# A change to a kernel

A Trainium2 kernel in raw Bass. Each change is traced through the code before it is run; then its result is given, and at the end why.

## The inputs

From the reference program:

~~~python
D_MODEL = 1024
BATCH = 1
SEQ = 256
DEPTH = 2
NORM_EPS = 1e-6
ROPE_THETA = 500000.0
A_HEADS = 4
A_HEAD_DIM = 64
A_WIDTH = A_HEADS * A_HEAD_DIM
A_DECAY_LORA = 64
A_ICLR_LORA = 64
A_GATE_LORA = 160
A_GN_EPS = 64e-5
A_SIZES = (A_WIDTH, A_WIDTH, A_WIDTH, A_DECAY_LORA, A_ICLR_LORA, A_GATE_LORA)
A_PROJ = sum(A_SIZES)
B_HEADS = 4
B_HEAD_DIM = 64
B_WIDTH = B_HEADS * B_HEAD_DIM
B_ROT_DIM = B_HEAD_DIM // 4
B_PATTERNS = ((128, 1), (512, 4), (2048, 16))
B_BLOCK = 128
B_PROJ = 3 * B_WIDTH
C_HEADS = 4
C_NOPE_DIM = 128
C_ROPE_DIM = 64
C_V_DIM = 128
C_Q_LORA = 256
C_KV_LORA = 128
C_WIDTH = C_HEADS * C_V_DIM
C_Q_BLOCK = 128
C_PROJ = C_Q_LORA + C_KV_LORA + C_ROPE_DIM
MIX_WIDTH = A_WIDTH + B_WIDTH + C_WIDTH
P_TOTAL = A_PROJ + B_PROJ + C_PROJ
D_FF = ((8 * D_MODEL + 767) // 768) * 256
HEAD_DIM = 64
MEM_HEADS = 4
MEM_WIDTH = MEM_HEADS * HEAD_DIM
SB_HEADS = (D_MODEL - MEM_WIDTH) // (2 * HEAD_DIM)
MOBA_HEADS = SB_HEADS
SB_WIDTH = SB_HEADS * HEAD_DIM
def setup_inputs(seed=0):
    out = dict(first_inputs(seed))
    for name, value in second_inputs(seed + 1).items():
        if name != "x":
            out[name + "_2"] = value
    return out
def setup_inputs(seed=0):
    import zlib
    import numpy as np
    out = dict(_drawn_inputs(seed))
    spreads = {}
    factors = {'attn_norm_g': 2.669,
     'a_decay_up': 5.286,
     'a_k_k': 7.391,
     'a_k_a': 5.259,
     'a_ln_w': 6.452,
     'a_ln_b': 5.55,
     'c_q_norm_g': 8.0,
     'c_kv_norm_g': 8.0,
     'final_norm_g': 2.668,
     'norm_g_2': 5.115,
     'mem_norm_g_2': 8.0,
     'final_norm_g_2': 2.797}
    for name, (base, spread) in spreads.items():
        noise = np.random.default_rng([zlib.crc32(name.encode()), seed]).standard_normal(out[name].shape)
        drawn = base * np.exp(spread * noise) if base else spread * noise
        out[name] = __import__('jax').numpy.asarray(drawn.astype(out[name].dtype))
    for name, factor in factors.items():
        out[name] = (out[name] * factor).astype(out[name].dtype)
    return out
~~~

## The kernel

This version passes the check below. Parts that the changes do not touch are left out, as marked.

~~~python
import math
from contextlib import ExitStack
import numpy as np
import concourse.bass as bass
from concourse import mybir
fp32 = mybir.dt.float32
f32r = mybir.dt.float32r
i32 = mybir.dt.int32
ALU = mybir.AluOpType
ACT = mybir.ActivationFunctionType
AX = mybir.AxisListType
T, D, DEPTH, P = 256, 1024, 2, 128
NT = T // P
KT = D // P
EPS = 1e-6
THETA = 500000.0
CHUNK = 2048
HD = 64
AW = 256
# ... lines 20 to 30 left out
C_OUT = 4
S_SBQ, S_SBK, S_MBQ, S_MBK, S_MEQ, S_GATE = 0, 3, 6, 9, 12, 14
N_PT2 = 22
C_MEM = 2
C_IN2 = 14
Q_G, Q_MU, Q_W0, Q_A0, Q_KK, Q_KA, Q_RK, Q_LW, Q_LB, Q_CQ, Q_CKV, Q_GF = 0, 8, 17, 19, 21, 23, 25, 27, 29, 31, 33, 34
N_PRM = 42
# ... lines 38 to 40 left out
    at = 0
# ... lines 42 to 50 left out
def constants():
    c = {array: np.zeros((P, w), np.float32) for array, w in WIDTH.items()}
    def put(name, a):
        array, at, w = CONSTS[name]
# ... lines 55 to 75 left out
    put("lev", np.concatenate(lev, 1))
    def rotation(dim, rot):
        r = np.zeros((P, P))
# ... lines 79 to 90 left out
    d0, d1 = np.zeros((P, P)), np.zeros((P, P))
    d0[:64, :64] = eye[:64, :64]
    d1[:64, 64:] = eye[:64, :64]
    put("dup", np.concatenate([d0, d1], 1))
    put("causal", np.concatenate([np.zeros((P, P)), np.where(col <= row, 0.0, NEG)], 1))
# ... lines 96 to 100 left out
    put("dil", np.concatenate([dilated(row, col), dilated(row + P, keys)], 1))
    past0, past1 = keys > row, (col > row)
    past = np.concatenate([past0, past1], 1)
# ... lines 104 to 106 left out
    inv = np.float32(THETA) ** (-np.arange(8, dtype=np.float32) * np.float32(2.0) / np.float32(16))
    ch = p % HD
    fr = np.where(ch < 16, inv[ch % 8], 0).astype(np.float32)
    ang = (fr[:, None] * np.arange(T, dtype=np.float32)[None, :]).astype(np.float32).astype(np.float64)
    put("cos2", np.cos(ang))
    put("sin2", np.sin(ang))
    fb = (1.0 / (THETA ** (np.arange(0, 16, 2) / 16))).astype(np.float32)
    fc = (1.0 / (THETA ** (np.arange(0, 64, 2) / 64))).astype(np.float32)
    put("freq", np.stack([np.where(ch < 16, fb[ch % 8], 0), fc[ch % 32]], 1))
    return c
class Chain:
    def __init__(self, eng, sem, own):
        self.eng, self.sem, self.own, self.count = eng, sem, own, {}
# ... lines 120 to 125 left out
        self.eng.wait_ge(self.sem(name), self.count[name])
    def __call__(self, ins, name=None):
# ... lines 128 to 160 stand in the diff
    return dram[(bass.ds(layer, 1), *index)].rearrange("a p n -> p (a n)")
class Kernel:
    def __init__(self, nc, ctx, io):
        self.nc, self.ctx, self.io = nc, ctx, io
        self.sems = {}
        self.X = self.sb("x_res", [P, NT, D])
# ... lines 167 to 172 stand in the diff
        self.cst_sb = {"both": self.sb("consts_both", [P, WIDTH["both"]])}
        self.banks = [ctx.enter_context(nc.psum_tensor(f"bank{i}", [P, 512], fp32)) for i in range(8)]
    def sb(self, name, shape, dt=fp32, c=None):
        return (c or self.ctx).enter_context(self.nc.sbuf_tensor(name, shape, dt))
    def sem(self, name):
        if name not in self.sems:
            self.sems[name] = self.ctx.enter_context(self.nc.semaphore(name))
        return self.sems[name]
    def cst(self, name):
        array, at, w = CONSTS[name]
        return self.cst_sb[array][:, at:at + w]
    def clear(self):
        with self.nc.Block() as block:
            @block.sync
# ... lines 187 to 213 stand in the diff
            self.nc.scalar.activation(scratch, src[:, t, :], ACT.Square, bias=self.cst("zero"),
                                      accum_out=self.SS[:, n + t:n + t + 1]).then_inc(self.sem(tag + "squares"), 1)
# ... lines 216 to 235 left out
    def mm_channel(self, pe, st, i, bank, HI, LO, tag=None):
        TE = self.nc.tensor
        hi, lo = (x.rearrange("p (k j c) -> p k j c", k=KT, j=2) for x in st.slot(i))
        for j in range(2):
            o = bank[:, j * T:(j + 1) * T]
            for k in range(KT):
                if tag is not None and j == 0:
                    pe.wait_ge(self.sem(tag + "h_lo"), k + 1)
                TE.matmul(o, hi[:, k, j, :], HI[:, k, :], start=(k == 0), stop=False)
                TE.matmul(o, hi[:, k, j, :], LO[:, k, :], start=False, stop=False)
                last = TE.matmul(o, lo[:, k, j, :], HI[:, k, :], start=False, stop=(k == KT - 1))
        last.then_inc(st.chunk_used, 1)
    def mm_token(self, pe, st, i, outs, ks, HI, LO, first, final, tag=None):
        TE = self.nc.tensor
        hi, lo = st.slot(i)
# ... lines 251 to 253 left out
        if tag is not None:
            steps.sort(key=lambda step: step[2])
        for t, n, x in steps:
            o, k, tt = outs[t][n], ks[x], slice(t * P, (t + 1) * P)
            if tag is not None:
                pe.wait_ge(self.sem(tag + "h_lo"), k + 1)
            at = slice(x * cols + n * w, x * cols + (n + 1) * w)
            TE.matmul(o, HI[:, k, tt], hi[:, at], start=(first and x == 0), stop=False)
            TE.matmul(o, HI[:, k, tt], lo[:, at], start=False, stop=False)
            last = TE.matmul(o, LO[:, k, tt], hi[:, at], start=False, stop=(final and x == len(ks) - 1))
        last.then_inc(st.chunk_used, 1)
class Attention:
    def __init__(self, K, c, tag, groups):
        self.K, self.groups = K, groups
        self.PR = K.sb("probs_" + tag, [P, NT, 4, T], c=c)
        self.PRT = K.sb("probsT_" + tag, [P, 4, 2 * T], c=c)
        self.NM = K.sb("neg_max_" + tag, [P, NT, 4], c=c)
        self.SU = K.sb("exp_sum_" + tag, [P, NT, 4], c=c)
# ... lines 272 to 280 left out
    def softmax_max(self, dve, ch, g, kt, scale, bias):
        V, nh = self.K.nc.vector, self.groups[g]
        for t in range(NT):
            n, i = kt[t], nh // 2
            dve.wait_ge(self.K.sem("scores"), NT * g + t + 1)
            for b in range(2):
                src = self.K.banks[(6 if t == 0 else 4) + b][:, 0:i * n].rearrange("p (i n) -> p i n", i=i)
                dst = self.PR[:, t, b:nh:2, 0:n]
                if bias is None:
                    ch.post(V.tensor_scalar(dst, src, scale, None, ALU.mult))
                else:
                    row = bias[t].rearrange("p (i n) -> p i n", i=1).to_broadcast([P, i, n])
                    ch.post(V.scalar_tensor_tensor(dst, src, scale, row, ALU.mult, ALU.add))
            ch.sync()
            V.tensor_reduce(self.NM[:, t, 0:nh], self.PR[:, t, 0:nh, 0:n], AX.X, ALU.max,
# ... lines 296 to 313 left out
    def transpose(self, pe, g, kt):
        full = kt[0] == T
        for x in range(self.groups[g]):
            if x == 0:
                pe.wait_ge(self.K.sem("probs"), NT * (g + 1))
            for s in range(NT):
                for t in range(NT):
                    if s * P < kt[t]:
                        at = s * T + (t * P if s == 0 or full else 0)
                        last = self.K.nc.tensor.transpose(
                            self.K.banks[4 + x][:, at:at + P], self.PR[:, t, x, s * P:(s + 1) * P],
                            self.K.cst("ident"))
            last.then_inc(self.K.sem("probs_T"), 1)
    def copy_T(self, act, g, kt):
        w = kt[0] + kt[1]
        for x in range(self.groups[g]):
            act.wait_ge(self.K.sem("probs_T"), self.before(g) + x + 1)
            self.K.nc.scalar.activation(self.PRT[:, x, 0:w], self.K.banks[4 + x][:, 0:w],
                                        ACT.Copy).then_inc(self.K.sem("probs_T_sb"), 1)
# ... lines 333 to 341 left out
def block_setup(K):
    nc, io, sem, RT = K.nc, K.io, K.sem, K.RT
    V = nc.vector
# ... lines 345 to 350 stand in the diff
            def _(sp):
                sp.dma_start(K.cst_sb["both"][:, :], io["consts_both"]).then_inc(sem("consts_in"), 16)
# ... lines 353 to 359 stand in the diff
                dve.wait_ge(sem("freq_in"), 16)
# ... lines 361 to 363 left out
                c2 = float(np.float32(int((2 * math.pi - c1) * 2 ** 21) / 2 ** 21))
                c3 = 2 * math.pi - c1 - c2
                magic = 1.5 * 2.0 ** 23
                pi = float(np.nextafter(np.float32(math.pi), np.float32(0)))
                for f in range(2):
# ... lines 369 to 375 left out
                    ch(V.tensor_scalar(r[:, :], ang[:, :], math.pi / 2, None, ALU.add))
# ... lines 377 to 384 stand in the diff
                act.wait_ge(sem("tables"), 1)
        K.clear()
def block_mix1(K, layer):
    nc, io, sem, cst, banks = K.nc, K.io, K.sem, K.cst, K.banks
    V, S, TE, G = nc.vector, nc.scalar, nc.tensor, nc.gpsimd
# ... lines 390 to 398 stand in the diff
        WUKV = SML[:, 2304:3328]
        PJ = K.sb("proj", [P, N_PT, T], c=c)
        DV = K.sb("dil_v", [P, NT, 256], c=c)
        at = Attention(K, c, "1", [4, 4])
# ... lines 403 to 438 left out
        prm = lambda q, i=0: PRM[:, q + i:q + i + 1]
        unit = lambda t, h: 4 * t + h
        def rope(src, rot, f, dst, ch, name):
            ch.post(V.tensor_tensor(R1[:, :, :], src, RT[:, 2 * f:2 * f + 1, :].to_broadcast([P, 2, T]), ALU.mult))
            ch(V.tensor_tensor(R2[:, :, :], two(rot), RT[:, 2 * f + 1:2 * f + 2, :].to_broadcast([P, 2, T]), ALU.mult))
            ch(V.tensor_tensor(dst, R1[:, :, :], R2[:, :, :], ALU.add), name)
        def token_mix(dve, ch, q):
            tiles = [t for t in (2 * q, 2 * q + 1) if t <= T_MISC]
            n, a = len(tiles), tiles[0]
            ch.post(V.tensor_tensor(DS[:, 0:n, 1:T], PJ[:, a:a + n, 0:T - 1], PJ[:, a:a + n, 1:T], ALU.subtract))
            ch(V.tensor_scalar(DS[:, 0:n, 0:1], PJ[:, a:a + n, 0:1], -1.0, None, ALU.mult))
            for x, t in enumerate(tiles):
                ch.post(V.scalar_tensor_tensor(PJ[:, t, :], DS[:, x, :], prm(Q_MU, t), PJ[:, t, :],
# ... lines 452 to 775 left out
        def attention_pe(pe):
# ... lines 777 to 816 left out
            for n, src in enumerate((CQR, CKR)):
                pe.wait_ge(sem("lat_sb"), 3 + n)
                TE.matmul(banks[4 + n][:, :], cst("rotc"), src, start=True, stop=True).then_inc(sem("lat_turned"), 1)
# ... lines 820 to 838 left out
        def attention_dve(dve, ch):
# ... lines 840 to 854 left out
            for j, q in enumerate((Q_CKV, Q_CQ, Q_CQ + 1)):
                ch.post(V.scalar_tensor_tensor(CN[:, j, :], PJ[:, T_CKV + j, :], prm(q), R1[:, min(j, 1), :],
# ... lines 857 to 859 left out
            for n, src in enumerate((CQR, CKR)):
                dve.wait_ge(sem("lat_turned"), n + 1)
                rope(src, banks[4 + n][:, :], 1, src, ch, "lat_roped")
# ... lines 863 to 869 left out
            for i in range(2):
                dve.wait_ge(sem("yc_hi"), i + 1)
                ch(V.tensor_tensor(LO[:, 4 + 2 * i:6 + 2 * i, :], two(banks[4 + i][:, :]),
                                   HI[:, 4 + 2 * i:6 + 2 * i, :].bitcast(fp32), ALU.subtract), "yc_lo")
        def attention_act(act):
# ... lines 875 to 881 left out
            S.activation(HI[:, 2:4, :], two(banks[4][:, :]), ACT.Copy).then_inc(sem("yb_hi"), 1)
# ... lines 883 to 890 left out
            for n, (dst, bank) in enumerate(outs):
                act.wait_ge(sem("lat_out"), n + 1)
                src = banks[bank][:, :] if n >= 6 else two(banks[bank][:, :])
                S.activation(dst, src, ACT.Copy).then_inc(sem("lat_sb"), 1)
# ... lines 895 to 902 left out
            for i in range(2):
                S.activation(HI[:, 4 + 2 * i:6 + 2 * i, :], two(banks[4 + i][:, :]), ACT.Copy).then_inc(sem("yc_hi"), 1)
# ... lines 905 to 917 stand in the diff
                for q in range(C_IN1):
# ... lines 919 to 924 left out
                    if q < C_IN1 - 1:
                        K.mm_channel(pe, st, q, bank, HI, LO, None if q else "")
                    else:
                        K.mm_token(pe, st, q, [[bank[:, 0:256]], [bank[:, 256:512]]], range(KT), HI, LO, True, True)
# ... lines 929 to 936 left out
                for q in range(C_OUT):
                    n, half_k = q // 2, q % 2
                    st.arrived(pe, C_IN1 + q)
                    K.mm_token(pe, st, C_IN1 + q, [[banks[2 * n + t][:, :]] for t in range(NT)],
                               range(4 * half_k, 4 * half_k + 4), HI, LO, half_k == 0, half_k == 1)
# ... lines 942 to 950 stand in the diff
                    if q == C_IN1 - 1:
                        act.wait_ge(st.chunk_used, q + 1)
                        for t in range(NT):
                            S.activation(DV[:, t, :], banks[4 + q % 4][:, t * T:(t + 1) * T], ACT.Copy,
                                         scale=K.RS[:, t:t + 1]).then_inc(sem("v_projected"), 1)
                    st.split_hi(act, q + 2)
# ... lines 957 to 960 left out
                    pass
# ... lines 962 to 973 stand in the diff
                K.rms_row(dve, "", banks[0], K.RSB[:, :])
                for q in range(C_IN1):
                    if q < C_IN1 - 1:
                        dve.wait_ge(st.chunk_used, q + 1)
# ... lines 978 to 981 left out
                    st.split_lo(dve, q + 2)
# ... lines 983 to 987 left out
                for q in range(C_IN1 + 2, N):
# ... lines 989 to 994 stand in the diff
            @block.gpsimd
# ... lines 996 to 999 left out
def block_ffn(K, layer):
    nc, io, sem, cst, banks = K.nc, K.io, K.sem, K.cst, K.banks
# ... lines 1002 to 1009 stand in the diff
        SIL = K.sb("silu", [P, NT, 512], c=c)
# ... lines 1011 to 1013 left out
        for w in FBLOCKS:
            for _ in range(2):
                m = KT * w // CHUNK
                units.append((n, m, w))
# ... lines 1018 to 1023 stand in the diff
        def transposes(pe, b):
            pe.wait_ge(sem("up_used"), NT * (b + 1))
            w = FBLOCKS[b]
            for q in range(w // T):
                if b:
                    pe.wait_ge(sem("gated_lo"), 2 * (b - 1) + q + 1)
                for j in range(2):
                    for t in range(NT):
                        last = TE.transpose(banks[6 + q][:, j * T + t * P:j * T + (t + 1) * P],
# ... lines 1033 to 1048 stand in the diff
                        pe.wait_ge(sem("up_used" if (s - 3) % 2 else "gate_used"), NT * ((s - 3) // 2 + 1))
                    outs = [[bk[:, 0:w]] for bk in pair(s)]
                    for q in range(m):
                        st.arrived(pe, a + q)
                        K.mm_token(pe, st, a + q, outs, range(q * KT // m, (q + 1) * KT // m), HI, LO, q == 0, q == m - 1,
# ... lines 1054 to 1066 left out
            def hi_T(act, b):
                for q in range(FBLOCKS[b] // T):
                    n = 2 * b + q
                    act.wait_ge(sem("gated_T"), n + 1)
                    S.activation(GHI[:, 4 * b + 2 * q:4 * b + 2 * q + 2, :], two(banks[6 + q][:, :]),
                                 ACT.Copy).then_inc(sem("gated_hi"), 1)
            def lo_T(dve, b):
                for q in range(FBLOCKS[b] // T):
                    dve.wait_ge(sem("gated_hi"), 2 * b + q + 1)
                    k = slice(4 * b + 2 * q, 4 * b + 2 * q + 2)
                    V.tensor_tensor(GLO[:, k, :], two(banks[6 + q][:, :]), GHI[:, k, :].bitcast(fp32),
# ... lines 1078 to 1086 stand in the diff
                    b, up = s // 2, s % 2
                    for q in range(m):
                        if q == m - 1:
                            act.wait_ge(st.chunk_used, a + m)
# ... lines 1091 to 1097 left out
                        if a + q + 3 < N:
                            st.split_hi(act, a + q + 3)
                    if not up and b:
                        hi_T(act, b - 1)
# ... lines 1102 to 1113 stand in the diff
                    b, up = s // 2, s % 2
                    for q in range(m):
                        if q == m - 1:
                            if up:
                                dve.wait_ge(sem("gate_used"), NT * (b + 1))
                                dve.wait_ge(st.chunk_used, a + m)
# ... lines 1120 to 1124 left out
                        if a + q + 3 < N:
                            st.split_lo(dve, a + q + 3)
                    if not up and b:
                        lo_T(dve, b - 1)
# ... lines 1129 to 1134 stand in the diff
                        xs = K.X[:, t, n * 512:(n + 1) * 512]
                        ch(V.tensor_tensor(xs, xs, banks[2 * t + n][:, :], ALU.add))
        K.clear()
def block_final(K, gain, out=None):
    nc, sem, X = K.nc, K.sem, K.X
    with ExitStack() as c:
        GB = K.sb("final_g_" + gain, [P, D], c=c)
        XS = K.sb("final_squares_" + gain, [P, D], c=c)
        with nc.Block() as block:
            @block.sync
            def _(sp):
                sp.dma_start(GB[:, :], K.io[gain]).then_inc(sem("gain_in"), 16)
                if out is not None:
                    sp.wait_ge(sem("final"), NT)
                    sp.dma_start(out.rearrange("b (t p) d -> p (b t) d", p=P), X[:, :, :]).then_inc(sem("stored"), 16)
                    sp.wait_ge(sem("stored"), 16)
            @block.scalar
            def _(act):
                K.rms(act, "", X, XS[:, :])
            @block.vector
            def _(dve):
                K.rms_inverse(dve, "")
                dve.wait_ge(sem("gain_in"), 16)
                for t in range(NT):
                    nc.vector.scalar_tensor_tensor(X[:, t, :], X[:, t, :], K.RS[:, t:t + 1], GB[:, :], ALU.mult,
                                                   ALU.mult).then_inc(sem("final"), 1)
        K.clear()
def block_mix2(K, layer):
    nc, io, sem, cst, banks = K.nc, K.io, K.sem, K.cst, K.banks
    V, S, TE, G = nc.vector, nc.scalar, nc.tensor, nc.gpsimd
    HI, LO = K.HI, K.LO
    N = C_MEM + C_IN2 + C_OUT
    MEM0, OUT0 = C_IN2, C_IN2 + C_MEM
# ... lines 1168 to 1175 stand in the diff
        MRS = K.sb("mem_rs_row", [P, T], c=c)
        spread = lambda row: row[:, :].rearrange("p (j t) -> p j t", j=1).to_broadcast([P, 2, T])
        MHI = K.sb("mem_hi", [P, KT, T], f32r, c)
        MLO = K.sb("mem_lo", [P, KT, T], f32r, c)
        MK = K.sb("mem_k", [P, 2, T], c=c)
        MV = K.sb("mem_v", [P, NT, 256], c=c)
        PJ = K.sb("proj2", [P, N_PT2, T], c=c)
        PV = K.sb("proj2_v", [P, 3, NT, 256], c=c)
        at = Attention(K, c, "2", [4, 2, 4])
# ... lines 1185 to 1193 left out
        rows = lambda x: slice(64 * (x % 2), 64 * (x % 2) + 64)
# ... lines 1195 to 1220 left out
        def stick_act(act):
            ch = Chain(act, sem, "act_step")
            sc = HD ** -0.5
            for h in range(6):
                act.wait_ge(sem("sb_s"), h + 1)
                ch.post(S.activation(ZS[:, h, :], banks[h % 4][:, 0:384], ACT.Copy, scale=sc), "sb_z")
# ... lines 1227 to 1248 left out
        def out_dve(dve, ch, bank, tile, n):
            w = slice(tile, tile + n)
            src = bank[:, 0:n * T].rearrange("p (j t) -> p j t", j=n)
            ch(V.tensor_tensor(MX[:, 0:n, :], src, GT[:, w, :], ALU.mult))
            ch(V.tensor_copy(HI[:, w, :], MX[:, 0:n, :]))
            ch(V.tensor_tensor(LO[:, w, :], MX[:, 0:n, :], HI[:, w, :].bitcast(fp32), ALU.subtract), "mixed_out")
# ... lines 1255 to 1279 left out
        def soft_dve(dve, ch):
            for i in range(3):
                dve.wait_ge(sem("turned"), i + 1)
                src = PJ[:, S_MBQ + 2 * i:S_MBQ + 2 * i + 2, :]
                tab = lambda n: cst(n).rearrange("p (j t) -> p j t", j=1).to_broadcast([P, 2, T])
                ch.post(V.tensor_tensor(R1[:, :, :], src, tab("cos2"), ALU.mult))
                ch(V.tensor_tensor(R2[:, :, :], two(banks[4 + i][:, :]), tab("sin2"), ALU.mult))
                ch(V.tensor_tensor(src, R1[:, :, :], R2[:, :, :], ALU.add), "roped")
# ... lines 1288 to 1298 left out
            return q < NCH or q == MEM0
# ... lines 1300 to 1312 stand in the diff
                for q in range(OUT0):
# ... lines 1314 to 1320 left out
                    if q == 6:
                        pe.wait_ge(sem("mem_in"), 16)
                        pe.wait_ge(sem("rs_row"), 1)
                        K.norm_transpose(pe, "mem_", MEM)
                    if q == 10:
                        pe.wait_ge(sem("mem_h_lo"), KT)
                        K.rms_spread(pe, "mem_", DG, banks[0])
                    bank = banks[4 + q % 4]
                    h, l = (MHI, MLO) if q >= MEM0 else (HI, LO)
                    if channel_major(q):
                        K.mm_channel(pe, st, q, bank, h, l, None if q else "")
                    else:
                        K.mm_token(pe, st, q, [[bank[:, 0:256]], [bank[:, 256:512]]], range(KT), h, l, True, True)
# ... lines 1334 to 1337 left out
                for q in range(C_OUT):
                    n, half_k = q // 2, q % 2
                    st.arrived(pe, OUT0 + q)
                    K.mm_token(pe, st, OUT0 + q, [[banks[2 * n + t][:, :]] for t in range(NT)],
# ... lines 1342 to 1350 stand in the diff
                    if q == 3:
                        act.wait_ge(sem("mem_in"), 16)
                        K.rms(act, "mem_", MEM, XN[:, :], NT)
                    if q == 6:
                        K.norm_hi(act, "mem_", PRM[:, KT:2 * KT], MHI)
                    if not channel_major(q):
                        act.wait_ge(st.chunk_used, q + 1)
                        act.wait_ge(sem("mem_rs"), 1)
                        for t in range(NT):
                            n = t if q < MEM0 else NT + t
                            dst = PV[:, q - NCH, t, :] if q < MEM0 else MV[:, t, :]
                            S.activation(dst, banks[4 + q % 4][:, t * T:(t + 1) * T], ACT.Copy,
                                         scale=K.RS[:, n:n + 1]).then_inc(sem("v_projected"), 1)
                    st.split_hi(act, q + 2)
# ... lines 1365 to 1367 left out
                stick_act(act)
# ... lines 1369 to 1380 stand in the diff
                K.rms_row(dve, "", banks[0], K.RSB[:, :])
                for q in range(OUT0):
                    if channel_major(q):
                        dve.wait_ge(st.chunk_used, q + 1)
# ... lines 1385 to 1387 left out
                    st.split_lo(dve, q + 2)
# ... lines 1389 to 1391 left out
                    if q == 6:
                        K.norm_lo(dve, "mem_", PRM[:, KT:2 * KT], MHI, MLO)
# ... lines 1394 to 1399 left out
                for q in range(OUT0 + 2, N):
# ... lines 1401 to 1406 stand in the diff
            @block.gpsimd
# ... lines 1408 to 1411 left out
def program(nc, io, out, stop=None):
    with ExitStack() as ctx:
        K = Kernel(nc, ctx, io)
        block_setup(K)
        with nc.Fori(0, DEPTH) as layer:
            block_mix1(K, layer)
            if stop != "mix1":
                block_ffn(K, layer)
        if stop in ("mix1", "stack1"):
            return block_final(K, "gain1", out)
        block_final(K, "gain1")
        with nc.Fori(0, DEPTH) as layer:
            block_mix2(K, layer)
# ... lines 1425 to 1428 left out
def flat_chunks(parts):
    return np.ascontiguousarray(np.stack([p.reshape(DEPTH, P, CHUNK) for p in parts], 1), dtype=np.float32)
# ... lines 1431 to 1433 left out
def columns(v):
    return v.reshape(DEPTH, -1, P).transpose(0, 2, 1)
def layout(a):
# ... lines 1437 to 1439 left out
    w = np.concatenate([w, np.zeros((DEPTH, D, 1), np.float32)], 2)
    pad = w.shape[2] - 1
    A, B, C = 0, 1056, 1824
    cols = np.concatenate([
# ... lines 1444 to 1448 left out
    io = {"w_mix1": flat_chunks(parts)}
    gate, up = (tiles_k(a[n], r(FF)) for n in ("ffn_w_gate", "ffn_w_up"))
    down = tiles_k(a["ffn_w_down"], r(D))
    parts, at = [], 0
    for wd in FBLOCKS:
        m = KT * wd // CHUNK
        for x in (gate, up):
            parts += [x[:, :, q * KT // m:(q + 1) * KT // m, at:at + wd] for q in range(m)]
        at += wd
    parts += [down[:, :, 2 * q:2 * q + 2, :] for q in range(FK // 2)]
    io["w_ffn"] = flat_chunks(parts)
    mu = np.zeros((DEPTH, 9 * P), np.float32)
    m = a["a_mu"]
    mu[:, 0:1024] = m[:, np.concatenate([768 + r(128), 896 + r(128), 256 + r(256), r(256), 512 + r(256)])]
    mu[:, 1024 + 64:1024 + 96] = m[:, 1024:1056]
    prm = [a["attn_norm_g"], mu, a["a_w0"], a["a_a0"], a["a_k_k"], a["a_k_a"], a["a_r_k"].reshape(DEPTH, AW),
           a["a_ln_w"], a["a_ln_b"], a["c_q_norm_g"], a["c_kv_norm_g"], a["ffn_norm_g"]]
    io["prm"] = np.ascontiguousarray(np.concatenate([columns(p) for p in prm], 2))
    small = np.zeros((DEPTH, P, N_SMALL), np.float32)
# ... lines 1468 to 1472 left out
    uq = np.concatenate([(head * 192 + r(128)[None]).ravel(), (head * 192 + 128 + r(64)[None]).ravel()])
    small[:, :, 768:2304] = tiles_k(a["c_w_uq"], uq).reshape(DEPTH, P, 1536)
    ukv = np.concatenate([(head * 256 + r(128)[None]).ravel(), (head * 256 + 128 + r(128)[None]).ravel()])
# ... lines 1476 to 1479 left out
    cols = np.concatenate([0 * s + r(s), 1 * s + r(s), 4 * s + r(s), 5 * s + r(s), 8 * s + r(256),
                           3 * s + r(s), 7 * s + r(s), 8 * s + 256 + r(256), 2 * s + r(s), 6 * s + r(s)])
# ... lines 1482 to 1488 stand in the diff
    for n, v in (("gain1", "final_norm_g"), ("gain2", "final_norm_g_2")):
        io[n] = np.ascontiguousarray(np.broadcast_to(a[v], (P, D)))
# ... lines 1491 to 1493 left out
def kernel(**inputs):
# ... lines 1495 to 1498 left out
    io = {n: nc.dram_tensor(f"in_{n}", a.shape, mybir.dt.from_np(a.dtype), kind="ExternalInput").ap()
# ... lines 1500 to 1504 left out
~~~

## The check

Each version is built for the chip and then run in the instruction-level simulator with its race detector on. The run must end, and the outputs must be finite and agree with the reference within bounds. A version can fail by a data race, a semaphore race, a deadlock, NaN or inf, wrong values, a read of memory that it has not written, or a refusal by the build. The simulator fills memory that was never written with NaN and refuses most reads of bytes that still belong to an earlier tile. The race detector takes semaphore waits and drains, with what follows from them, as order. Queue order serves between TensorE's matmuls and transposes, except in the row-tile case below; on another engine it does not order a compute instruction's write after an earlier compute instruction's read, whatever the distance. It also counts as data races, when nothing orders them, two engines on one PSUM bank and 32-partition quadrant, reads included; two matmuls from different row tiles of one tiling mode into one bank and quadrant; and two Pool instructions in which different Q7 cores both read or both write the same 16 partitions, the cores being counted from each operand's start partition. A wait on an engine's compute instruction covers its earlier compute instructions. Most reads of SBUF or PSUM bytes last written under another tensor's name are refused, padding included.

## Change 1, to the kernel above

~~~diff
--- before.py
+++ after.py
@@ -128,33 +128,57 @@
         self.post(ins, name)
         self.sync(name)
 class Stream:
-    def __init__(self, nc, ctx, sem, tag, raw, split):
-        self.nc, self.RAW, self.SPL = nc, raw, split
-        self.raw = ctx.enter_context(nc.sbuf_tensor(f"w_raw_{tag}", [P, raw, CHUNK], fp32))
-        self.hi = ctx.enter_context(nc.sbuf_tensor(f"w_hi_{tag}", [P, split, CHUNK], f32r))
-        self.lo = ctx.enter_context(nc.sbuf_tensor(f"w_lo_{tag}", [P, split, CHUNK], f32r))
-        self.chunk_in = [sem(f"chunk_in{i}") for i in range(raw)]
-        self.hi_ready, self.lo_ready, self.chunk_used = sem("hi_ready"), sem("lo_ready"), sem("chunk_used")
+    def __init__(self, K, raw, split):
+        self.nc, self.raw, self.split = K.nc, raw, split
+        self.RAW, self.SPL = len(raw), len(split)
+        self.chunk_in = [K.sem(f"chunk_in{i}") for i in range(self.RAW)]
+        self.hi_ready, self.lo_ready, self.chunk_used = K.sem("hi_ready"), K.sem("lo_ready"), K.sem("chunk_used")
     def load(self, sp, i, src):
-        if i >= self.RAW:
-            sp.wait_ge(self.hi_ready, i - self.RAW + 1)
-            sp.wait_ge(self.lo_ready, i - self.RAW + 1)
-        sp.dma_start(self.raw[:, i % self.RAW, :], src).then_inc(self.chunk_in[i % self.RAW], 16)
+        if i >= self.RAW and i > self.RAW:
+            sp.wait_ge(self.hi_ready, i - self.RAW)
+            sp.wait_ge(self.lo_ready, i - self.RAW)
+        sp.dma_start(self.raw[i % self.RAW], src).then_inc(self.chunk_in[i % self.RAW], 16)
     def split_hi(self, act, i):
-        act.wait_ge(self.chunk_in[i % self.RAW], 16 * (i // self.RAW + 1))
+        loads = i // self.RAW + (i % self.RAW >= 2)
+        if loads:
+            act.wait_ge(self.chunk_in[i % self.RAW], 16 * loads)
         if i >= self.SPL:
             act.wait_ge(self.chunk_used, i - self.SPL + 1)
-        self.nc.scalar.activation(self.hi[:, i % self.SPL, :], self.raw[:, i % self.RAW, :],
-                                  ACT.Copy).then_inc(self.hi_ready, 1)
+        self.hi_part(self.raw[i % self.RAW], self.split[i % self.SPL]).then_inc(self.hi_ready, 1)
     def split_lo(self, dve, i):
-        dve.wait_ge(self.hi_ready, i + 1)
-        self.nc.vector.tensor_tensor(self.lo[:, i % self.SPL, :], self.raw[:, i % self.RAW, :],
-                                     self.hi[:, i % self.SPL, :].bitcast(fp32),
-                                     ALU.subtract).then_inc(self.lo_ready, 1)
+        dve.wait_ge(self.hi_ready, i)
+        self.lo_part(self.raw[i % self.RAW], self.split[i % self.SPL]).then_inc(self.lo_ready, 1)
+    def hi_part(self, raw, split):
+        return self.nc.scalar.activation(split[0], raw, ACT.Copy)
+    def lo_part(self, raw, split):
+        return self.nc.vector.tensor_tensor(split[1], raw, split[0].bitcast(fp32), ALU.subtract)
     def arrived(self, pe, i):
-        pe.wait_ge(self.lo_ready, i + 1)
+        if i:
+            pe.wait_ge(self.lo_ready, i)
     def slot(self, i):
-        return self.hi[:, i % self.SPL, :], self.lo[:, i % self.SPL, :]
+        return self.split[i % self.SPL]
+class Ahead:
+    def __init__(self, K, st, n, raw, split):
+        self.K, self.st, self.n, self.raw, self.split = K, st, n, raw, split
+    def load(self, sp, src):
+        st = self.st
+        for x in range(2):
+            last = max([i for i in range(self.n) if st.raw[i % st.RAW] is self.raw[x]], default=0)
+            if last:
+                sp.wait_ge(st.hi_ready, last)
+                sp.wait_ge(st.lo_ready, last)
+            sp.dma_start(self.raw[x], src[x]).then_inc(self.K.sem("ahead_in"), 16)
+            sp.wait_ge(self.K.sem("ahead_in"), 16 * (x + 1))
+    def split_hi(self, act):
+        st = self.st
+        act.wait_ge(self.K.sem("ahead_in"), 16)
+        last = max([i for i in range(self.n) if st.split[i % st.SPL] is self.split], default=None)
+        if last is not None:
+            act.wait_ge(st.chunk_used, last + 1)
+        st.hi_part(self.raw[0], self.split).then_inc(self.K.sem("ahead_hi"), 1)
+    def split_lo(self, dve):
+        dve.wait_ge(self.K.sem("ahead_hi"), 1)
+        self.st.lo_part(self.raw[0], self.split)
 def two(ap):
     return ap.rearrange("p (j t) -> p j t", j=2)
 def row_of(dram, layer, *index):
@@ -167,6 +191,11 @@
         self.RT = self.sb("rope_tables", [P, 4, T])
         self.HI = self.sb("act_hi", [P, KT, T], f32r)
         self.LO = self.sb("act_lo", [P, KT, T], f32r)
+        self.PRM = self.sb("prm", [P, N_PRM])
+        raw = self.sb("w_raw", [P, 2, CHUNK])
+        hi, lo = self.sb("w_hi", [P, 2, CHUNK], f32r), self.sb("w_lo", [P, 2, CHUNK], f32r)
+        self.raw = [raw[:, i, :] for i in range(2)]
+        self.split = [(hi[:, i, :], lo[:, i, :]) for i in range(2)]
         self.SS = self.sb("norm_ss", [P, 2 * NT])
         self.RS = self.sb("norm_rs", [P, 2 * NT])
         self.RSB = self.sb("norm_rs_row", [P, T])
@@ -187,27 +216,27 @@
             def _(sp):
                 numbers = [s.num for s in self.sems.values()]
                 sp.sem_clear(range(min(numbers), max(numbers) + 1))
-    def norm_transpose(self, pe, tag, src):
+    def norm_transpose(self, pe, tag, src, b=0):
         for k in range(KT):
             for t in range(NT):
                 at = (k % 2) * T + t * P
-                last = self.nc.tensor.transpose(self.banks[k // 2][:, at:at + P],
+                last = self.nc.tensor.transpose(self.banks[b + k // 2][:, at:at + P],
                                                 src[:, t, k * P:(k + 1) * P], self.cst("ident"))
             if k % 2:
                 last.then_inc(self.sem(tag + "transposed"), 1)
-    def norm_hi(self, act, tag, g, HI):
+    def norm_hi(self, act, tag, g, HI, b=0):
         for k in range(KT):
             if k % 2 == 0:
                 act.wait_ge(self.sem(tag + "transposed"), k // 2 + 1)
-            self.nc.scalar.activation(HI[:, k, :], self.banks[k // 2][:, (k % 2) * T:(k % 2 + 1) * T],
+            self.nc.scalar.activation(HI[:, k, :], self.banks[b + k // 2][:, (k % 2) * T:(k % 2 + 1) * T],
                                       ACT.Identity, bias=self.cst("zero"),
                                       scale=g[:, k:k + 1]).then_inc(self.sem(tag + "h_hi"), 1)
-    def norm_lo(self, dve, tag, g, HI, LO):
+    def norm_lo(self, dve, tag, g, HI, LO, b=0):
         for k in range(KT):
             if k % 2 == 0:
                 dve.wait_ge(self.sem(tag + "h_hi"), k + 2)
             self.nc.vector.scalar_tensor_tensor(
-                LO[:, k, :], self.banks[k // 2][:, (k % 2) * T:(k % 2 + 1) * T], g[:, k:k + 1],
+                LO[:, k, :], self.banks[b + k // 2][:, (k % 2) * T:(k % 2 + 1) * T], g[:, k:k + 1],
                 HI[:, k, :].bitcast(fp32), ALU.mult, ALU.subtract).then_inc(self.sem(tag + "h_lo"), 1)
     def rms(self, act, tag, src, scratch, n=0):
         for t in range(NT):
@@ -345,6 +374,7 @@
     with ExitStack() as c:
         K.cst_sb["first"] = K.sb("freq_consts", [P, WIDTH["first"]], c=c)
         POSI = K.sb("pos_i", [P, T], i32, c)
+        ahead = Ahead(K, Stream(K, K.raw, K.split), 0, K.raw, K.split[0])
         pos, ang, turns, r = (K.sb(f"rope_{n}", [P, T], c=c) for n in ("pos", "ang", "turns", "r"))
         with nc.Block() as block:
             @block.sync
@@ -353,7 +383,10 @@
                 sp.dma_start(K.cst_sb["first"][:, :], io["consts_first"]).then_inc(sem("freq_in"), 16)
                 sp.dma_start(POSI[:, :], io["positions"]).then_inc(sem("pos_in"), 16)
                 sp.dma_start(K.X[:, :, :], io["x"].rearrange("b (t p) d -> p (b t) d", p=P)).then_inc(sem("x_in"), 16)
+                sp.dma_start(K.PRM[:, :], io["prm"][0]).then_inc(sem("prm_in"), 16)
+                ahead.load(sp, [io["w_mix1"][0, i] for i in range(2)])
                 sp.wait_ge(sem("x_in"), 16)
+                sp.wait_ge(sem("prm_in"), 16)
             @block.vector
             def _(dve):
                 ch = Chain(dve, sem, "dve_step")
@@ -377,8 +410,10 @@
                     ch(V.tensor_scalar(turns[:, :], r[:, :], pi, -2 * math.pi, ALU.is_gt, ALU.mult))
                     ch(V.tensor_tensor(r[:, :], r[:, :], turns[:, :], ALU.add))
                     ch(V.tensor_scalar(RT[:, 2 * f, :], r[:, :], pi, -pi, ALU.min, ALU.max), "angles")
+                ahead.split_lo(dve)
             @block.scalar
             def _(act):
+                ahead.split_hi(act)
                 act.wait_ge(sem("angles"), 2)
                 act.wait_ge(sem("consts_in"), 16)
                 nc.scalar.activation(RT[:, :, :], RT[:, :, :], ACT.Sin, bias=K.cst("zero")).then_inc(sem("tables"), 1)
@@ -390,9 +425,10 @@
     HI, LO, RT = K.HI, K.LO, K.RT
     with ExitStack() as c:
         K.cst_sb["first"] = K.sb("consts_first", [P, WIDTH["first"]], c=c)
-        st = Stream(nc, c, sem, "mix1", 2, 2)
+        st = Stream(K, K.raw, K.split)
         N = C_IN1 + C_OUT
-        PRM = K.sb("prm", [P, N_PRM], c=c)
+        ahead = Ahead(K, st, N, K.raw[::-1], K.split[1])
+        PRM = K.PRM
         SML = K.sb("small_w", [P, N_SMALL], c=c)
         UP = SML[:, 0:768].rearrange("p (a c) -> p a c", a=3)
         WUQ = SML[:, 768:2304].rearrange("p (k c) -> p k c", k=2)
@@ -905,13 +941,12 @@
         with nc.Block() as block:
             @block.sync
             def _(sp):
-                sp.dma_start(PRM[:, :], row_of(io["prm"], layer, slice(None), slice(None))).then_inc(sem("prm_in"), 16)
-                st.load(sp, 0, row_of(io["w_mix1"], layer, 0, slice(None), slice(None)))
-                st.load(sp, 1, row_of(io["w_mix1"], layer, 1, slice(None), slice(None)))
+                st.load(sp, 2, row_of(io["w_mix1"], layer, 2, slice(None), slice(None)))
                 sp.dma_start(K.cst_sb["first"][:, :], io["consts_first"]).then_inc(sem("consts_in"), 16)
                 sp.dma_start(SML[:, :], row_of(io["small"], layer, slice(None), slice(None))).then_inc(sem("small_in"), 16)
-                for i in range(2, N):
+                for i in range(3, N):
                     st.load(sp, i, row_of(io["w_mix1"], layer, i, slice(None), slice(None)))
+                ahead.load(sp, [row_of(io["w_ffn"], layer, i, slice(None), slice(None)) for i in range(2)])
             @block.tensor
             def _(pe):
                 K.norm_transpose(pe, "", K.X)
@@ -942,9 +977,7 @@
             @block.scalar
             def _(act):
                 ch = Chain(act, sem, "act_step")
-                act.wait_ge(sem("prm_in"), 16)
                 K.norm_hi(act, "", PRM[:, Q_G:Q_G + KT], HI)
-                st.split_hi(act, 0)
                 K.rms(act, "", K.X, XN[:, D:2 * D])
                 st.split_hi(act, 1)
                 for q in range(C_IN1):
@@ -962,12 +995,11 @@
                 rwkv_act_end(act, ch)
                 for q in range(C_IN1 + 2, N):
                     st.split_hi(act, q)
+                ahead.split_hi(act)
             @block.vector
             def _(dve):
                 ch = Chain(dve, sem, "dve_step")
-                dve.wait_ge(sem("prm_in"), 16)
                 K.norm_lo(dve, "", PRM[:, Q_G:Q_G + KT], HI, LO)
-                st.split_lo(dve, 0)
                 K.rms_inverse(dve, "")
                 K.rms_diagonal(dve, "", XN)
                 st.split_lo(dve, 1)
@@ -989,6 +1021,8 @@
                     st.split_lo(dve, q)
                 for n in range(2):
                     dve.wait_ge(st.chunk_used, C_IN1 + 2 * n + 2)
+                    if n:
+                        ahead.split_lo(dve)
                     for t in range(NT):
                         xs = K.X[:, t, n * 512:(n + 1) * 512]
                         ch(V.tensor_tensor(xs, xs, banks[2 * n + t][:, :], ALU.add))
@@ -1002,8 +1036,11 @@
     V, S, TE = nc.vector, nc.scalar, nc.tensor
     HI, LO = K.HI, K.LO
     with ExitStack() as c:
-        st = Stream(nc, c, sem, "ffn", 4, 3)
-        GF = K.sb("ffn_g", [P, KT], c=c)
+        raw = K.sb("w_raw_ffn", [P, 2, CHUNK], c=c)
+        split = K.sb("w_hi_ffn", [P, CHUNK], f32r, c), K.sb("w_lo_ffn", [P, CHUNK], f32r, c)
+        st = Stream(K, [K.raw[1], K.raw[0], raw[:, 0, :], raw[:, 1, :]],
+                    [K.split[1], K.split[0], (split[0][:, :], split[1][:, :])])
+        GF = K.PRM[:, Q_GF:Q_GF + KT]
         XN = K.sb("ffn_squares", [P, D], c=c)
         GHI = K.sb("gated_hi", [P, FK, T], f32r, c)
         GLO = K.sb("gated_lo", [P, FK, T], f32r, c)
@@ -1018,6 +1055,7 @@
                 n += m
         first_down = n
         N = n + FK // 2
+        ahead = Ahead(K, st, N, K.raw, K.split[0])
         NB = len(FBLOCKS)
         pair = lambda s: (banks[2 * (s % 3)], banks[2 * (s % 3) + 1])
         last_chunk = [a + m - 1 for a, m, _ in units]
@@ -1033,16 +1071,19 @@
                                             GU[:, t, (2 * q + j) * P:(2 * q + j + 1) * P], cst("ident"))
                 last.then_inc(sem("gated_T"), 1)
         def load(sp):
-            sp.dma_start(GF[:, :], row_of(io["prm"], layer, slice(None), slice(Q_GF, Q_GF + KT))).then_inc(sem("g_in"), 16)
-            for i in range(N):
+            for i in range(2, N):
                 st.load(sp, i, row_of(io["w_ffn"], layer, i, slice(None), slice(None)))
+            sp.wait_ge(sem("h_lo"), KT)
+            sp.dma_start(K.PRM[:, :], row_of(io["prm_after_ffn"], layer, slice(None), slice(None))).then_inc(sem("prm_in"), 16)
+            ahead.load(sp, [row_of(io["w_after_ffn"], layer, i, slice(None), slice(None)) for i in range(2)])
+            sp.wait_ge(sem("prm_in"), 16)
         with nc.Block() as block:
             @block.sync
             def _(sp):
                 load(sp)
             @block.tensor
             def _(pe):
-                K.norm_transpose(pe, "", K.X)
+                K.norm_transpose(pe, "", K.X, 2)
                 for s, (a, m, w) in enumerate(units):
                     b, up = s // 2, s % 2
                     if s >= 3:
@@ -1078,9 +1119,8 @@
                                     ALU.subtract).then_inc(sem("gated_lo"), 1)
             @block.scalar
             def _(act):
-                act.wait_ge(sem("g_in"), 16)
-                K.norm_hi(act, "", GF, HI)
-                for i in range(3):
+                K.norm_hi(act, "", GF, HI, 2)
+                for i in range(1, 3):
                     st.split_hi(act, i)
                 K.rms(act, "", K.X, XN[:, :])
                 for s, (a, m, w) in enumerate(units):
@@ -1102,12 +1142,12 @@
                 hi_T(act, NB - 1)
                 for i in range(first_down + 3, N):
                     st.split_hi(act, i)
+                ahead.split_hi(act)
             @block.vector
             def _(dve):
                 ch = Chain(dve, sem, "dve_step")
-                dve.wait_ge(sem("g_in"), 16)
-                K.norm_lo(dve, "", GF, HI, LO)
-                for i in range(3):
+                K.norm_lo(dve, "", GF, HI, LO, 2)
+                for i in range(1, 3):
                     st.split_lo(dve, i)
                 K.rms_inverse(dve, "")
                 for s, (a, m, w) in enumerate(units):
@@ -1129,6 +1169,7 @@
                 lo_T(dve, NB - 1)
                 for i in range(first_down + 3, N):
                     st.split_lo(dve, i)
+                ahead.split_lo(dve)
                 dve.wait_ge(st.chunk_used, N)
                 for t in range(NT):
                     for n in range(2):
@@ -1168,8 +1209,9 @@
     NCH = N_PT2 // 2
     with ExitStack() as c:
         K.cst_sb["second"] = K.sb("consts_second", [P, WIDTH["second"]], c=c)
-        st = Stream(nc, c, sem, "mix2", 2, 2)
-        PRM = K.sb("prm2", [P, 2 * KT], c=c)
+        st = Stream(K, K.raw, K.split)
+        ahead = Ahead(K, st, N, K.raw, K.split[0])
+        PRM = K.PRM
         MEM = K.sb("mem", [P, NT, D], c=c)
         XN = K.sb("mix2_squares", [P, D], c=c)
         DG = K.sb("rs_diagonal", [P, T], c=c)
@@ -1300,13 +1342,15 @@
         with nc.Block() as block:
             @block.sync
             def _(sp):
-                sp.dma_start(PRM[:, :], row_of(io["prm2"], layer, slice(None), slice(None))).then_inc(sem("prm_in"), 16)
-                st.load(sp, 0, row_of(io["w_mix2"], layer, 0, slice(None), slice(None)))
-                st.load(sp, 1, row_of(io["w_mix2"], layer, 1, slice(None), slice(None)))
+                st.load(sp, 2, row_of(io["w_mix2"], layer, 2, slice(None), slice(None)))
                 sp.dma_start(K.cst_sb["second"][:, :], io["consts_second"]).then_inc(sem("consts_in"), 16)
                 sp.dma_start(MEM[:, :, :], io["mem"]).then_inc(sem("mem_in"), 16)
-                for i in range(2, N):
+                for i in range(3, N):
                     st.load(sp, i, row_of(io["w_mix2"], layer, i, slice(None), slice(None)))
+                sp.wait_ge(sem("mem_h_lo"), KT)
+                sp.dma_start(PRM[:, :], row_of(io["prm_after_mix2"], layer, slice(None), slice(None))).then_inc(sem("prm_in"), 16)
+                ahead.load(sp, [row_of(io["w_after_mix2"], layer, i, slice(None), slice(None)) for i in range(2)])
+                sp.wait_ge(sem("prm_in"), 16)
             @block.tensor
             def _(pe):
                 K.norm_transpose(pe, "", K.X)
@@ -1342,9 +1386,7 @@
                                range(4 * half_k, 4 * half_k + 4), HI, LO, half_k == 0, half_k == 1)
             @block.scalar
             def _(act):
-                act.wait_ge(sem("prm_in"), 16)
                 K.norm_hi(act, "", PRM[:, 0:KT], HI)
-                st.split_hi(act, 0)
                 K.rms(act, "", K.X, XN[:, :])
                 st.split_hi(act, 1)
                 for q in range(OUT0):
@@ -1369,12 +1411,11 @@
                 soft_act(act)
                 for q in range(OUT0 + 2, N):
                     st.split_hi(act, q)
+                ahead.split_hi(act)
             @block.vector
             def _(dve):
                 ch = Chain(dve, sem, "dve_step")
-                dve.wait_ge(sem("prm_in"), 16)
                 K.norm_lo(dve, "", PRM[:, 0:KT], HI, LO)
-                st.split_lo(dve, 0)
                 K.rms_inverse(dve, "")
                 K.rms_diagonal(dve, "", DG)
                 st.split_lo(dve, 1)
@@ -1401,6 +1442,8 @@
                     st.split_lo(dve, q)
                 for n in range(2):
                     dve.wait_ge(st.chunk_used, OUT0 + 2 * n + 2)
+                    if n:
+                        ahead.split_lo(dve)
                     for t in range(NT):
                         xs = K.X[:, t, n * 512:(n + 1) * 512]
                         ch(V.tensor_tensor(xs, xs, banks[2 * n + t][:, :], ALU.add))
@@ -1482,7 +1525,12 @@
     t = tiles_k(a["w_in_2"], cols)
     parts = [t[..., 256 * q:256 * (q + 1)] for q in range(C_IN2)] + [mk, mv] + out_chunks(a["w_out_2"])
     io["w_mix2"] = flat_chunks(parts)
-    io["prm2"] = np.ascontiguousarray(np.concatenate([columns(a["norm_g_2"]), columns(a["mem_norm_g_2"])], 2))
+    prm2 = np.zeros((DEPTH, P, N_PRM), np.float32)
+    prm2[:, :, 0:2 * KT] = np.concatenate([columns(a["norm_g_2"]), columns(a["mem_norm_g_2"])], 2)
+    nxt = np.minimum(r(DEPTH) + 1, DEPTH - 1)
+    io["w_after_mix2"], io["prm_after_mix2"] = io["w_mix2"][nxt, 0:2], prm2[nxt]
+    io["w_after_ffn"] = np.concatenate([io["w_mix1"][1:, 0:2], io["w_mix2"][0:1, 0:2]])
+    io["prm_after_ffn"] = np.concatenate([io["prm"][1:], prm2[0:1]])
     io["mem"] = np.ascontiguousarray(a["mem_2"].reshape(NT, P, D).transpose(1, 0, 2))
     io["x"] = a["x"]
     io["positions"] = np.ascontiguousarray(np.broadcast_to(a["positions"].astype(np.int32), (P, T)))
~~~

### Trace

1. The diff, in order.
- `Stream` takes outside lists of raw and split slots. Chunk 0 is no longer loaded or split in its own block and chunk 1 is no longer loaded there, so the `hi_ready` and `lo_ready` counts and the `chunk_in` counts of slots 0 and 1 shift.
- `Ahead` is new: it loads chunks 0 and 1 of the next block and splits chunk 0, using `ahead_in` and `ahead_hi`.
- `Kernel.__init__` makes `prm`, `w_raw`, `w_hi` and `w_lo` persistent.
- The norm helpers gain a bank base `b`.
- Setup loads PRM and mix1 chunks 0 and 1, and splits chunk 0.
- mix1: waits on `prm_in` and the splits of chunk 0 go; `ahead` runs with reversed raw and `split[1]`.
- ffn: slots are mixed from persistent and local buffers, GF is a slice of PRM, the norm moves to banks 2 to 5, and PRM is reloaded at the end.
- mix2: the same pattern, with a PRM reload after `mem_h_lo`.
- `layout` adds four arrays and widens `prm2` to 42 columns.

2. Do the chunk counts fit with RAW=2? `loads = i // self.RAW + (i % self.RAW >= 2)`: i=1 gives 0 (preloaded), i=2 and i=3 give 1 (wait 16), i=4 gives 2 (wait 32). The loads into slot 0 are 2, 4, 6, so the counts agree. `load(2)` has no wait, because its old content, chunk 0, was split in the previous block. `load(3)` waits `hi_ready` and `lo_ready` >= 1, which is chunk 1's split. `load(4)` waits 2, which is chunk 2.

3. With RAW=4 (ffn): i=1 gives 0; i=2 and i=3 give 1; i=4 and i=5 give 1, their slot's first load; i=6 gives 2. `load(4)` overwrites `K.raw[1]`, which held chunk 0; `load(5)` waits 1. These are right. `arrived(pe, i)` waits `lo_ready` >= i, exactly chunk i. `chunk_used` still counts chunk 0, so `i - self.SPL + 1` stays valid.

4. Do slots match across blocks? Setup puts chunk 0 in `K.raw[0]`/`K.split[0]` and chunk 1 in `K.raw[1]`; mix1 uses that order. mix1's `K.raw[::-1], K.split[1]` puts ffn chunk 0 in `K.raw[1]` and chunk 1 in `K.raw[0]`; ffn lists `[K.raw[1], K.raw[0], ...]` and `[K.split[1], K.split[0], ...]`. ffn hands on `K.raw, K.split[0]`, which both mix1 and mix2 expect. The slices are stored once in lists, so `is` compares the same objects, the reversed list included.

5. Last uses in ffn. D_FF is 2816, FK=22. Taking FBLOCKS as five of 512 and one of 256 (its line is left out), there are 22 unit chunks and 11 down chunks, N=33. `K.raw[0]` is st slot 1, last i=29; `K.raw[1]` is slot 0, last i=32; `hi_ready` reaches 32, so the waits can be met. `K.split[0]` is split slot 1, last i=31, wait `chunk_used` >= 32. In mix2, N=20: raw 18 and 19, split last 18, wait 19. In all blocks the formula is generic, so C_IN1's hidden value does not matter.

6. Could `ahead` deadlock? ACT splits all chunks first, then waits `ahead_in` 16. SP needs the splits of ordinary chunks and, in ffn and mix2, `h_lo` and `mem_h_lo`, which ACT and DVE have issued before `ahead.split_hi` and `ahead.split_lo`. In mix1 and mix2 DVE reaches it after `chunk_used` shows all chunks used, so PE is done. In ffn PE needs no result of `ahead`. In setup, DVE raises `angles` before `ahead.split_lo`, and ACT runs `ahead.split_hi` before waiting on `angles`. No cycle.

7. Could `ahead_in` be met by mixed DMA increments? The Trainium skill's DMA page warns of two DMAs in flight on one semaphore. Here `sp.wait_ge(self.K.sem("ahead_in"), 16 * (x + 1))` stands after each start, so the second is not issued before the first has landed. Both have landed when SP leaves, so the clear meets no pending increment.

8. `ahead.split_lo` raises no semaphore. Its write of lo is read by PE in the next block, and its raw is overwritten by the next `load(2)`. What orders them is the end of the block. The passing code already depends on that: `block_final` for `gain1` lets DVE raise `final`, which no one awaits, before `clear` resets it on SP. Its overwrite of lo in its own block is covered: ACT waits `chunk_used` before raising `ahead_hi`, and DVE waits on that.

9. PE no longer waits at chunk 0; what did that wait cover? In ffn it used to put the matmuls after DVE's whole `norm_lo`, since `split_lo(0)` followed it. The first unit writes banks 0 and 1; the norm now reads banks 2 to 5, so they do not meet. The next unit writes banks 2 and 3 at chunk a=m>=1, where `arrived` waits `lo_ready` >= 1, after `norm_lo` in DVE's queue; ACT's reads are covered by `h_hi`. Banks 4 and 5 come later still.

10. HI and LO for chunk 0 in ffn: `pe.wait_ge(self.sem(tag + "h_lo"), k + 1)` covers them when a tag is passed. The call's last argument is on a line left out; its trailing comma shows one exists, and the mix blocks pass `None if q else ""`. In mix1 and mix2 chunk 0 writes bank 4, away from norm banks 0 to 3. The tag wait is printed there, and `norm_lo` waits `h_hi` k+2 first.

11. PRM reuse. In ffn the overwrite waits `h_lo` >= 8: DVE has finished with GF, and its wait on `h_hi` 8 covers ACT. In mix2 it waits `mem_h_lo` >= 8; both columns groups 0:8 and 8:16 have been read by then, as DVE and ACT run the first norm before the mem norm. Both reloads end with `prm_in` awaited. mix1 does not overwrite PRM, so its columns 34 to 41 reach ffn. Whether any hidden line still waits for `prm_in` in mix1 cannot be seen; the printed users were ACT and DVE, and both waits are removed.

12. Values on the host: `w_after_ffn[0]` is mix1 layer 1, `[1]` is mix2 layer 0; `prm_after_ffn` goes alike, both parts 42 wide. `nxt` is [1, 1]: mix2 layer 0 prepares layer 1, and layer 1 prepares unused data in bounds. `block_final` between the stacks touches no slot.

13. Space: raw, hi and lo are 16 KiB each, 48 in all, as mix1 and mix2 had. ffn had 10 slots of 8 KiB, and has 48 + 16 + 16 = 80 KiB again. PRM adds 136 bytes in ffn and 104 in mix2. Operands keep their engines, and the tensors are read under the names they were written.

14. Weighing: no printed line gives a fault. The riskiest new access is PE's read of chunk 0's lo, written by an unsignalled DVE instruction in the block before; the block's end closes it. Next comes ffn's early first matmul, closed by `K.norm_transpose(pe, "", K.X, 2)` and the tag wait. What remains are hidden lines and a small space margin. The forecast is that it passes.

Verdict before the run: it passes the check (chance of passing: 85 in 100).

### Result

The version passed the check.

## Why change 1 passed

A near version failed with a data race:

~~~text
PsumBankConflict: PSUM bank conflict (core 0): PE WRITE(bank0) and the earlier DVE READ(bank0) both use PSUM bank 0, partitions 0-31, and nothing orders them: the earlier instruction is DVE instruction #210 and engine PE is only synchronized with DVE instructions through #209.
[cut]
~~~

From that version to this one:

~~~diff
--- before.py
+++ after.py
@@ -217,25 +217,25 @@
                 numbers = [s.num for s in self.sems.values()]
                 sp.sem_clear(range(min(numbers), max(numbers) + 1))
-    def norm_transpose(self, pe, tag, src):
+    def norm_transpose(self, pe, tag, src, b=0):
         for k in range(KT):
             for t in range(NT):
                 at = (k % 2) * T + t * P
-                last = self.nc.tensor.transpose(self.banks[k // 2][:, at:at + P],
+                last = self.nc.tensor.transpose(self.banks[b + k // 2][:, at:at + P],
                                                 src[:, t, k * P:(k + 1) * P], self.cst("ident"))
             if k % 2:
                 last.then_inc(self.sem(tag + "transposed"), 1)
-    def norm_hi(self, act, tag, g, HI):
+    def norm_hi(self, act, tag, g, HI, b=0):
         for k in range(KT):
             if k % 2 == 0:
                 act.wait_ge(self.sem(tag + "transposed"), k // 2 + 1)
-            self.nc.scalar.activation(HI[:, k, :], self.banks[k // 2][:, (k % 2) * T:(k % 2 + 1) * T],
+            self.nc.scalar.activation(HI[:, k, :], self.banks[b + k // 2][:, (k % 2) * T:(k % 2 + 1) * T],
                                       ACT.Identity, bias=self.cst("zero"),
                                       scale=g[:, k:k + 1]).then_inc(self.sem(tag + "h_hi"), 1)
-    def norm_lo(self, dve, tag, g, HI, LO):
+    def norm_lo(self, dve, tag, g, HI, LO, b=0):
         for k in range(KT):
             if k % 2 == 0:
                 dve.wait_ge(self.sem(tag + "h_hi"), k + 2)
             self.nc.vector.scalar_tensor_tensor(
-                LO[:, k, :], self.banks[k // 2][:, (k % 2) * T:(k % 2 + 1) * T], g[:, k:k + 1],
+                LO[:, k, :], self.banks[b + k // 2][:, (k % 2) * T:(k % 2 + 1) * T], g[:, k:k + 1],
                 HI[:, k, :].bitcast(fp32), ALU.mult, ALU.subtract).then_inc(self.sem(tag + "h_lo"), 1)
     def rms(self, act, tag, src, scratch, n=0):
@@ -1084,5 +1084,5 @@
             @block.tensor
             def _(pe):
-                K.norm_transpose(pe, "", K.X)
+                K.norm_transpose(pe, "", K.X, 2)
                 for s, (a, m, w) in enumerate(units):
                     b, up = s // 2, s % 2
@@ -1120,5 +1120,5 @@
             @block.scalar
             def _(act):
-                K.norm_hi(act, "", GF, HI)
+                K.norm_hi(act, "", GF, HI, 2)
                 for i in range(1, 3):
                     st.split_hi(act, i)
@@ -1147,5 +1147,5 @@
             def _(dve):
                 ch = Chain(dve, sem, "dve_step")
-                K.norm_lo(dve, "", GF, HI, LO)
+                K.norm_lo(dve, "", GF, HI, LO, 2)
                 for i in range(1, 3):
                     st.split_lo(dve, i)
~~~

The easiest place to break is the start of `block_ffn`. The change makes `arrived(pe, 0)` wait on nothing. Before it, that wait on `lo_ready` came after `st.split_lo(dve, 0)`, and so after all of `norm_lo`. What remains is the per-k wait on `h_lo`, `k + 1`.

In the near version the norm transposes fill banks 0 to 3, and `norm_lo` reads bank 0 twice, for k=0 and k=1. The first unit's `pair(0)` is banks 0 and 1. Its first matmul may start once `h_lo` is 1, while the k=1 read of bank 0 is still open. The message fits: PE is synchronized through #209, likely k=0, and the open read is #210, likely k=1.

With `K.norm_transpose(pe, "", K.X, 2)` and the same base in `norm_hi` and `norm_lo`, the norm uses banks 2 to 5. The first unit no longer meets them. `pair(1)` uses banks 2 and 3, but the earlier `arrived(pe, 1)` waits `lo_ready` >= 1, which DVE raises only after `norm_lo`.

The deciding rule, one engine's write against another's read of one bank and quadrant, is in the message and in the Trainium skill's PSUM page.

On a chip. No chip run of this version is shown, and a pass in the simulator leaves that open.

The trace in hindsight. The forecast was right. Step 9 decided it: it asked what the removed chunk 0 wait had covered and closed it with banks 0 and 1 against 2 to 5. Step 10 cleared the mix blocks, where chunk 0 writes bank 4. One detail of step 8 is inexact: after mix1 the raw slot read by `ahead.split_lo` is `K.raw[1]`, which ffn overwrites at `load(4)`, as step 3 says, and not at `load(2)`; the end of the block orders it either way. Step 14 ranked the unsignalled `lo` write above the bank reuse; the near run shows that the bank reuse was the live risk. Step 5 rested on a guess at FBLOCKS, step 10 on a left-out argument, and step 11 left hidden `prm_in` waits open. The near message supports the `h_lo` wait in ffn, since PE is synchronized with DVE part-way. The pass settles, for the checker, the block-end order of step 8, the hidden waits and the space.

To carry over. When a change removes the first chunk's arrival wait, list the PSUM reads that this wait also ordered. Compare their banks with the first matmul's output, counting every read of a bank against a per-k semaphore.
